# A change to a kernel

A Trainium2 kernel in raw Bass. Each change is traced through the code before it is run; then its result is given, and at the end why.

## The inputs

From the reference program:

~~~python
D_MODEL = 1024
BATCH = 1
SEQ = 256
DEPTH = 2
CHUNK = 64
N_MIXERS = 2
N_LAYERS_A = (DEPTH + 1) // 2
N_LAYERS_B = DEPTH // 2
A_HEADS = 8
A_HEAD_DIM = 64
A_V_DIM = 2 * A_HEAD_DIM
Q_BLOCK = 128
T5_BUCKETS = 32
T5_MAX_DIST = 1024
B_HEADS = 16
B_HEAD_DIM = D_MODEL // B_HEADS
LEFT_CHUNKS = 8
BAND = (LEFT_CHUNKS + 1) * CHUNK
MAX_REL = 256
N_EXPERTS = 16
N_GROUPS = 4
E_PER_GROUP = N_EXPERTS // N_GROUPS
TOPK_GROUPS = 1
TOP_K = 2
D_FF_EXPERT = 512
NORM_EPS = 1e-6
NEG_INF = -1e30
DEPTH_2 = 1
GRID_W = 64
CTX_LEN = 256
HEAD_DIM = 64
EPS = 1e-6
A_WIDTH = D_MODEL // 4
A_HEADS_2 = A_WIDTH // HEAD_DIM
A_CHUNK = 128
B_WIDTH = D_MODEL // 2
B_HEADS_2 = B_WIDTH // HEAD_DIM
B_KV_HEADS = 2
B_GROUP = B_HEADS_2 // B_KV_HEADS
B_KV_WIDTH = B_KV_HEADS * HEAD_DIM
ROPE_AXIS_DIM = HEAD_DIM // 2
ROPE_BASE = 10000.0
C_WIDTH = D_MODEL // 4
C_HEADS = C_WIDTH // HEAD_DIM
C_CHUNK = 64
MIX_WIDTH = A_WIDTH + B_WIDTH + C_WIDTH
OFF_B = 2 * A_WIDTH
OFF_KV = OFF_B + B_WIDTH
def setup_inputs(seed=0):
    out = dict(first_inputs(seed))
    for name, value in second_inputs(seed + 1).items():
        if name != "x":
            out[name + "_2"] = value
    return out
def setup_inputs(seed=0):
    import zlib
    import numpy as np
    out = dict(_drawn_inputs(seed))
    spreads = {}
    factors = {'norm_mix_g': 4.008,
     'a_q_gain': 5.161,
     'a_k_gain': 3.963,
     'a_subln_g': 2.673,
     'b_q_gain': 8.0,
     'b_k_gain': 8.0,
     'b_rel_bias': 4.716,
     'ctx_2': 4.488,
     'b_mod_2': 3.204,
     'norm1_w_2': 8.0,
     'b_s_2': 8.0,
     'q_norm_w_2': 8.0,
     'k_norm_w_2': 8.0,
     'hgrn_norm_w_2': 8.0,
     'norm2_w_2': 4.99,
     'b_grp_2': 7.396,
     'b_exp_2': 45.439}
    for name, (base, spread) in spreads.items():
        noise = np.random.default_rng([zlib.crc32(name.encode()), seed]).standard_normal(out[name].shape)
        drawn = base * np.exp(spread * noise) if base else spread * noise
        out[name] = __import__('jax').numpy.asarray(drawn.astype(out[name].dtype))
    for name, factor in factors.items():
        out[name] = (out[name] * factor).astype(out[name].dtype)
    return out
~~~

## The kernel

This version passes the check below. Parts that the changes do not touch are left out, as marked.

~~~python
from contextlib import ExitStack
import math
import numpy as np
import concourse.bass as bass
from concourse import mybir
F32 = mybir.dt.float32
I32 = mybir.dt.int32
U32 = mybir.dt.uint32
ALU = mybir.AluOpType
ACT = mybir.ActivationFunctionType
AX = mybir.AxisListType
P = 128
D = 1024
KT = D // P
S = 256
TT = S // P
# ... lines 17 to 22 left out
HEAD = 64
EPS = 1e-6
NEG = -1e30
FAR = -3e38
LAMBDA_INIT = 0.8 - 0.6 * math.exp(-0.3 * 0)
SUB = 16
NSUB = S // SUB
# ... lines 30 to 33 left out
GROUPS = 4
# ... lines 35 to 37 left out
V_GAIN = 216
GAIN_AQ, GAIN_AK, GAIN_BQ, GAIN_BK, GAIN_Q2, GAIN_K2, GAIN_O2, GAIN_SUB = range(V_GAIN, V_GAIN + 8)
N_VEC = V_GAIN + 8
C_ID, C_FLIP, C_TRI, C_ONE = 0, 128, 256, 384
C_SEL = 512
# ... lines 43 to 49 left out
N_CST = C_MOD + 4
C2_SPREAD = 0
# ... lines 52 to 60 left out
    for sl in range(16):
# ... lines 62 to 77 left out
    same = p[:, None] // SUB == p[None, :] // SUB
# ... lines 79 to 91 left out
def make_turn():
    at = {}
    def turn(sem, n=1):
        at[sem.name] = at.get(sem.name, 0) + n
        return at[sem.name]
    return turn
def program(nc, x, c, ada_w, ada_b, norm_mix_g, norm_ffn_g, t5_bias, a_w_qkv, a_q_gain, a_k_gain, a_lambda,
# ... lines 99 to 102 left out
    with ExitStack() as ctx:
        def sb(name, shape, dt=F32):
            return ctx.enter_context(nc.sbuf_tensor(name, shape, dt))
        def sem(name):
            return ctx.enter_context(nc.semaphore(name))
        ring = [sb(f"ring{s}", [P, KT * CHUNK]) for s in range(NSLOT)]
        xT = sb("xT", [P, KT, S])
        hh = sb("hh", [P, KT, 2 * S])
        sq = sb("sq", [P, KT * S])
        cst, cst2 = sb("cst", [P, N_CST]), sb("cst2", [32, N_CST2])
        vec = sb("vec", [P, N_VEC])
        csil = sb("csil", [P, KT, 32])
        modrow = sb("modrow", [P, CHUNK])
        mod = sb("mod", [P, 3, N_MOD])
        modc = sb("modc", [P, 2 * KT])
        gain1, gain2 = sb("gain1", [P, 3, KT]), sb("gain2", [P, 3, KT])
        gainc = sb("gainc", [P, KT])
        qscale = sb("qscale", [P, 4])
        rt, rstd = sb("rt", [P, S]), sb("rstd", [P, S])
        rw, rb = sb("rw", [P, KT, 16]), sb("rb", [P, 16])
# ... lines 123 to 129 stand in the diff
            n = int(np.prod(shape))
            v = arena[:, at:at + n]
            if len(shape) == 2:
                v = v.rearrange("p (a b) -> p a b", a=shape[0])
            elif len(shape) == 3:
                v = v.rearrange("p (a b c) -> p a b c", a=shape[0], b=shape[1])
            elif len(shape) == 4:
                v = v.rearrange("p (a b c d) -> p a b c d", a=shape[0], b=shape[1], c=shape[2])
            return v
        vecrow = view(0, 2, P)
        t5row = arena[0:8, 256:768]
        lamrow = arena[0:1, 768:1024]
        lamtmp = arena[0:1, 1024:1160]
        bucket = arena[0:32, 1160:1672]
        t5b = arena[0:32, 1672:1680]
# ... lines 145 to 152 stand in the diff
        hid, hidT = view(3072, FF), view(3584, FT, 2 * SLOTS)
        gate_act = sq[:, 0:FF]
        y_sel = view(4096, D)
        pick = view(5120, TT, 2 * SLOTS)
        pick_g = view(5376, TT, 2 * SLOTS)
        spread_g = view(5632, S)
        slot_of, gate_of = view(5888, TT, 130), view(6148, TT, 130)
        r0 = 6408
        ctx_tok = view(7300, TT, D)
        ws = view(9348, 4, P)
        bs = arena[0:1, 9860:10372]
        cT = view(10372, KT, S)
# ... lines 165 to 171 stand in the diff
        bsub, lks, qq = view(2056, 2, 2, S), view(3080, 2, 2, S), view(4104, 2, 2, S)
        sc, dm = view(5128, 2, P), view(10752, 4, P)
# ... lines 174 to 179 stand in the diff
        nlk = hh[:, :, S:2 * S]
        lnb = sq[:, :].rearrange("p (a b c) -> p a b c", a=2, b=2)
        oT = hh[:, :, S:2 * S]
        ymix = hh[:, :, 0:S]
        def K(at, n=P, rows=P):
            return cst[0:rows, at:at + n]
        ident, ones = K(C_ID), K(C_ONE)
        bank = [ctx.enter_context(nc.psum_tensor(f"bank{i}", [P, 512], F32)) for i in range(2)]
        pair = [ctx.enter_context(nc.psum_tensor(f"pair{i}", [P, 2, 512], F32)) for i in range(2)]
        b = [bank[0][:, :], bank[1][:, :], pair[0][:, 0, :], pair[0][:, 1, :], pair[1][:, 0, :], pair[1][:, 1, :]]
# ... lines 190 to 194 left out
        t5_row, t5_out, bias_in = sem("t5_row"), sem("t5_out"), sem("bias_in")
        l2_in, out_done = sem("l2_in"), sem("out_done")
        full = [sem(f"slot_full{s}") for s in range(NSLOT)]
        dve_step, act_step = sem("dve_step"), sem("act_step")
        eps_ready, turned, vec_ready, csil_ready = sem("eps_ready"), sem("turned"), sem("vec_ready"), sem("csil_ready")
        x_ready, mod_rows, modrow_ready = sem("x_ready"), sem("mod_rows"), sem("modrow_ready")
        mod_cols, mod_ready = sem("mod_cols"), sem("mod_ready")
# ... lines 202 to 204 left out
        qk_proj, raw_ready, rs_ready, bc_ps, norm_ready = (sem(n) for n in ("qk_proj", "raw_ready", "rs_ready", "bc_ps", "norm_ready"))
        v_proj, v_ready, flip_ps, bias_ready = (sem(n) for n in ("v_proj", "v_ready", "flip_ps", "bias_ready"))
        scores_ps, s_added, max_ready, exp_ready, prob_ready = (sem(n) for n in ("scores_ps", "s_added", "max_ready", "exp_ready", "prob_ready"))
        turn_ps, probT_ready, pv_ps, o_ready = (sem(n) for n in ("turn_ps", "probT_ready", "pv_ps", "o_ready"))
# ... lines 209 to 213 left out
        prod_ready, sc_ps, sc_ready, dm_ready = (sem(n) for n in ("prod_ready", "sc_ps", "sc_ready", "dm_ready"))
# ... lines 215 to 242 left out
        MOD_QK, MOD_ATTN = (range(4, 12), range(20, 28)), (range(12, 20), range(28, 36))
# ... lines 244 to 312 left out
        def _(sp):
# ... lines 314 to 339 left out
            def experts(l):
                E, M = EXPERTS[l], MOE[l]
# ... lines 342 to 377 left out
            sp.dma_start(bias[:, 0:8, :], bass.AP(t5_dram.tensor, 0, [[1, P], [512, 8], [1, S]])).then_inc(bias_in, 16)
# ... lines 379 to 383 left out
            sp.dma_start(bias[:, :, :], bass.AP(b_rel_bias.tensor, 1, [[1, P], [513, 16], [1, S]])).then_inc(bias_in, 16)
# ... lines 385 to 387 left out
            after_experts(1, moe_at[1])
            for n in range(moe_at[1] + NSLOT, moe_at[2]):
                load(n)
            experts(2)
            for t in range(TT):
# ... lines 393 to 398 stand in the diff
        def cols(t):
            return slice(t * P, (t + 1) * P)
        def half(m):
            return slice(m * HEAD, (m + 1) * HEAD)
        def mod_columns(g):
            l, n = divmod(g, 12)
# ... lines 405 to 412 left out
        def update_bank(d, hp, tile):
            return b[2 * tile + hp] if d == 0 else b[6 + hp] if tile == 1 else b[hp]
# ... lines 415 to 423 left out
        def route_layout(E):
            at, r = r0, {}
# ... lines 426 to 443 left out
        def _(pe):
            turn = make_turn()
            mm = nc.tensor.matmul
            def chunk_in(n):
                s = slot_of_chunk(n)
                pe.wait_ge(full[s], turn(full[s], 16))
                return R8[s]
# ... lines 451 to 456 left out
            def mod_turn(g):
                o, width = mod_columns(g)
                pe.wait_ge(modrow_ready, g + 1)
                if g >= 1:
                    pe.wait_ge(mod_ready, g)
# ... lines 462 to 470 left out
            def qkv(l):
                at = qkv_at[l]
                pe.wait_ge(h_ready, turn(h_ready))
                def project(sl):
                    if sl % 4 == 0:
                        project.w = chunk_in(at[sl // 4])
                    for k in range(KT):
                        last = mm(b[sl % 2][:, 0:S], project.w[:, k, cols(sl % 4)], hh[:, k, 0:S],
                                  start=(k == 0), stop=(k == KT - 1))
                    last.then_inc(qk_proj, 1)
                def sums(sl):
                    pe.wait_ge(raw_ready, turn(raw_ready))
                    last = mm(b[2][0:32, 0:S], K(C_SEL + 32 * sl, 32), sq[:, (sl % 8) * S:(sl % 8 + 1) * S],
                              start=(sl == 0), stop=(sl == 15))
                    if sl == 15:
                        last.then_inc(ssq_ps, 1)
                project(0)
                for sl in range(1, 16):
                    project(sl)
                    sums(sl - 1)
                    if sl % 2 == 1:
                        mod_products(MOD_QK[l][sl // 2], b[3])
                    else:
# ... lines 494 to 531 stand in the diff
                def transposes(u):
                    qt = u % TT
                    pe.wait_ge(prob_ready, turn(prob_ready))
                    if u >= 1:
# ... lines 536 to 542 stand in the diff
                    if h >= 1:
                        pe.wait_ge(o_ready, 8 * l + h)
                    wide = P // maps
                    for m in range(maps):
                        rows = slice(m * wide, (m + 1) * wide)
                        for kt in range(TT):
                            last = mm(b[7][rows, kt * P:S], v_tok[:, kt, h * P + m * wide:h * P + (m + 1) * wide],
# ... lines 550 to 558 stand in the diff
                    if u % 2 == 0 and u >= 2:
                        mod_turn(MOD_ATTN[l][u // 2 - 1])
                    if u % TT == TT - 1:
                        values(u // TT)
                mod_turn(MOD_ATTN[l][-1])
                pe.wait_ge(o_ready, turn(o_ready, 8))
                if l == 0:
                    for h in range(8):
                        last = mm(b[6][0:16, 0:S], K(C_SEL8 + 16 * h, 16), sq[:, h * S:(h + 1) * S],
                                  start=(h == 0), stop=(h == 7))
                    last.then_inc(ssq_ps, 1)
                    pe.wait_ge(rs_ready, turn(rs_ready))
                    for h in range(8):
                        if h >= 2:
                            pe.wait_ge(norm_ready, turn(norm_ready))
                        at2 = C2_SPREAD + P * h
                        mm(b[4 + h % 2][:, 0:S], cst2[0:16, at2:at2 + P], rstd[0:16, :],
                           start=True, stop=True).then_inc(bc_ps, 1)
                    pe.wait_ge(norm_ready, turn(norm_ready, 2))
# ... lines 578 to 588 left out
            def route(l):
                E = EXPERTS[l]
# ... lines 591 to 677 left out
            def hybrid():
# ... lines 679 to 727 left out
                mm(b[7][0:32, :], K(C_SEL, 32), sq[:, 4 * S:6 * S], start=True, stop=True).then_inc(ssq_ps, 1)
                pe.wait_ge(rs_ready, turn(rs_ready))
                for j in range(4):
                    at2 = C2_SPREAD + P * j
                    last = mm(b[j // 2][:, j % 2 * S:(j % 2 + 1) * S], cst2[0:32, at2:at2 + P], rstd[0:32, :],
                              start=True, stop=True)
                    if j % 2 == 1:
                        last.then_inc(bc_ps, 1)
                mm(b[2], cst2[0:32, C2_SPREAD:C2_SPREAD + P], sq[0:32, 6 * S:8 * S], start=True, stop=True).then_inc(bc_ps, 1)
                for g in range(3):
                    pe.wait_ge(norm_ready, turn(norm_ready))
                    if g < 2:
                        last = mm(b[g], K(C_ROT), q2[:, 2 * g:2 * g + 2, :], start=True, stop=True)
                    else:
                        last = mm(b[2][:, 0:S], K(C_ROT), k2[:, 0:S], start=True, stop=True)
                    last.then_inc(bc_ps, 1)
                pe.wait_ge(norm_ready, turn(norm_ready, 3))
                for g in range(2):
                    mm(b[2 + g], K(C_DUP + P * g), k2, start=True, stop=True).then_inc(bc_ps, 1)
                pe.wait_ge(norm_ready, turn(norm_ready, 2))
# ... lines 748 to 763 stand in the diff
                    if hd >= 2:
                        pe.wait_ge(o_ready, 16 + hd - 1)
                    for kt in range(4):
                        last = mm(b[4 + hd % 2][half(hd % 2), 0:S], vb[:, kt, half(hd // 4)], pT2[:, kt, :],
# ... lines 768 to 776 stand in the diff
                pe.wait_ge(o_ready, 24)
                pe.wait_ge(decays_ready, 2)
                for n in range(4):
                    for kt in range(4):
                        last = nc.tensor.transpose(b[n][:, cols(kt)], LK[:, n // 2, n % 2, cols(kt)], ident)
                    last.then_inc(keys_turned, 1)
                pe.wait_ge(key_tok_ready, 4)
                for d in range(2):
                    for hp in range(2):
                        for c in range(TT):
                            for m in range(2):
                                at5 = (d * 2 + hp) * HEAD
                                last = mm(b[5][half(m), at5:at5 + HEAD], key_tok[:, d, hp, TT + c, half(m)],
                                          vh[:, TT + c, half(2 * hp + m)], start=(c == 0), stop=(c == TT - 1))
                last.then_inc(keys_turned, 1)
                def updates(d, tile):
                    for hp in range(2):
                        for m in range(2):
                            last = mm(update_bank(d, hp, tile)[half(m), :], key_tok[:, d, hp, tile, half(m)],
                                      v_spread[:, tile, 2 * hp + m, :], start=True, stop=True)
# ... lines 797 to 800 left out
                updates(1, 1)
                pe.wait_ge(state_ready, 1)
                for q in range(2 * SUB):
                    d, i = divmod(q, SUB)
                    if q == 10:
                        pe.wait_ge(state_ready, NSUB // 2 + 1)
# ... lines 807 to 818 stand in the diff
                    own = slice(j * SUB, (j + 1) * SUB)
                    for hp in range(2):
                        for m in range(2):
# ... lines 822 to 827 stand in the diff
                        pe.wait_ge(dmT_ready, w - 1)
                    for n in range(4):
                        last = nc.tensor.transpose((b[2], b[0])[w % 2][:, cols(n)], dm[:, n, :], ident)
                    last.then_inc(dm_ps, 1)
                for w in range(len(UNITS)):
                    turn_scores(w)
                for hp in range(2):
                    pe.wait_ge(dmT_ready, 2 * hp + 2)
                    for t in range(TT):
                        for m in range(2):
                            for d in range(2):
                                last = mm(b[7][half(m), hp * S + t * P:hp * S + (t + 1) * P], vh[:, t, half(2 * hp + m)],
# ... lines 840 to 845 left out
                pe.wait_ge(rs_ready, turn(rs_ready))
                for j in range(2):
                    at2 = C2_SPREAD + P * j
                    last = mm(b[5][:, j * S:(j + 1) * S], cst2[0:32, at2:at2 + P], rstd[0:32, :], start=True, stop=True)
                last.then_inc(bc_ps, 1)
# ... lines 851 to 854 left out
            nc.tensor.transpose(b[0][:, P:N_VEC], vecrow[0:rest, 1, :], K(C_ID, rest, rest)).then_inc(vec_ps, 1)
# ... lines 856 to 859 left out
            mm(b[6][:, 0:1], K(C_ONE, P, 1), lamtmp[:, 132:133], start=True, stop=True).then_inc(lam_bc, 1)
# ... lines 861 to 864 left out
            pe.wait_ge(mod_ready, len(MOD_START))
# ... lines 866 to 884 left out
        def _(act):
# ... lines 886 to 889 left out
            def root(src, dst, n, rows=P):
                fn(dst, src, ACT.Sqrt, bias=eps[0:rows, :], scale=1.0 / n).then_inc(rt_ready, 1)
# ... lines 892 to 895 left out
            def mod_copy(g, bank):
                act.wait_ge(mod_rows, g + 1)
                fn(modrow[:, :], bank, ACT.Copy).then_inc(modrow_ready, 1)
            def qkv(l):
                for sl in range(16):
                    act.wait_ge(qk_proj, turn(qk_proj))
                    fn(raw[:, sl, :], b[sl % 2][:, 0:S], ACT.Copy)
                    fn(sq[:, (sl % 8) * S:(sl % 8 + 1) * S], b[sl % 2][:, 0:S], ACT.Square).then_inc(raw_ready, 1)
                    if sl % 2 == 1:
                        mod_copy(MOD_QK[l][sl // 2], b[3])
                act.wait_ge(ssq_ps, turn(ssq_ps))
                root(b[2][0:32, 0:S], rt[0:32, :], HEAD, 32)
                for n in range(2):
                    for t in range(TT):
                        act.wait_ge(v_proj, turn(v_proj))
                        fn(v_tok[:, t, n * 512:(n + 1) * 512], b[t], ACT.Copy).then_inc(v_ready, 1)
            def attention(l):
                maps = 1 if l == 0 else 2
                def exps(u):
# ... lines 915 to 928 stand in the diff
                    fn(probT[:, 0:qt + 1, 0:maps, cols(qt)],
                       b[6][:, 0:(qt + 1) * maps * P].rearrange("p (k m q) -> p k m q", k=qt + 1, m=maps),
                       ACT.Copy).then_inc(probT_ready, 1)
                    if qt == TT - 1:
                        act.wait_ge(pv_ps, turn(pv_ps))
                        last = fn(oT[:, h, :], b[7][:, 0:S], ACT.Copy)
# ... lines 935 to 940 left out
            def route(l):
# ... lines 942 to 945 left out
                for n in range(4):
                    act.wait_ge(h_turned, turn(h_turned))
                    fn(h_tok[:, n // 2, n % 2 * 512:(n % 2 + 1) * 512], b[n], ACT.Copy).then_inc(h_tok_ready, 1)
                if l == 2:
                    act.wait_ge(gap_ready, 1)
                    fn(route_gap_exp, route_gap, ACT.Exp).then_inc(gap_exp, 1)
            def experts(l):
# ... lines 953 to 956 left out
                fn(x_sel[:, 0:4, :], b[0].rearrange("p (k s) -> p k s", k=4), ACT.Copy).then_inc(M["sel_a"], 1)
                with act.Fori(0, n) as i:
# ... lines 959 to 963 left out
                    fn(x_sel[:, 0:4, :], b[0].rearrange("p (k s) -> p k s", k=4), ACT.Copy).then_inc(M["sel_a"], 1)
                    act.wait_ge(M["hid_turned"], i + 1)
                    fn(hidT, b[4].rearrange("p (f s) -> p f s", f=FT), ACT.Copy).then_inc(M["hidT_ready"], 1)
                    act.wait_ge(M["down_a"], i + 1)
                    fn(y_sel[:, 0:512], b[5], ACT.Copy).then_inc(M["y_a"], 1)
                act.wait_ge(M["added"], n * 4 + 2)
            def hybrid():
                for n in range(4):
                    act.wait_ge(turned, turn(turned))
                    fn(cT[:, 2 * n:2 * n + 2, :], b[1 + n].rearrange("p (k t) -> p k t", k=2), ACT.Copy).then_inc(act_step, 1)
                norm(xT[:, :, :])
                act.wait_ge(h_ready, 5)
                act.wait_ge(act_step, 4)
                norm(cT)
                for idx, (n, part) in enumerate(PARTS):
# ... lines 979 to 988 left out
                    elif name in ("zf", "zb"):
                        last = fn(z[:, int(name == "zb"), num, :], o, ACT.Copy)
                    elif name == "vb":
                        last = fn(vb[:, num, :], o[:, 0:P], ACT.Copy)
                    else:
                        last = fn((q2 if name == "q" else vh)[:, num, :], o[:, 0:S], ACT.Copy)
                    last.then_inc(in_ready, 1)
                act.wait_ge(turned, turn(turned))
                fn(wsT, b[4].rearrange("p (h t) -> p h t", h=4), ACT.Copy).then_inc(in_ready, 1)
                act.wait_ge(vm_sums, 1)
                fn(vm_stat[:, 8:16], vm_stat[:, 0:8], ACT.Sqrt, bias=eps[:, :], scale=1.0 / HEAD).then_inc(vm_rt, 1)
                act.wait_ge(in_ready, len(PARTS))
                fn(sq[:, 0:4 * S], q2.rearrange("p j t -> p (j t)"), ACT.Square).then_inc(raw_ready, 1)
                fn(sq[:, 4 * S:6 * S], k2, ACT.Square).then_inc(raw_ready, 1)
                act.wait_ge(ssq_ps, turn(ssq_ps))
                root(b[6][0:32, 0:S], rt[0:32, :], HEAD, 32)
# ... lines 1005 to 1017 stand in the diff
                        act.wait_ge(pv_ps, turn(pv_ps))
                        fn(ymix[half(hd % 2), 2 + hd // 2, :], b[4 + hd % 2][half(hd % 2), 0:S], ACT.Copy).then_inc(o_ready, 1)
                zz = z.rearrange("p a b t -> p (a b t)")
                act.wait_ge(norm_ready, 16 + 8 + 16 + 8)
                fn(sq[:, :], zz, ACT.Abs).then_inc(act_step, 1)
                act.wait_ge(act_step, 5)
                fn(sq[:, :], sq[:, :], ACT.Exp, scale=-1.0).then_inc(act_step, 1)
                act.wait_ge(act_step, 6)
                fn(sq[:, :], sq[:, :], ACT.Ln, bias=1.0).then_inc(ln_ready, 1)
                act.wait_ge(log_ready, 1)
                fn(qq.rearrange("p a b t -> p (a b t)"), bsub.rearrange("p a b t -> p (a b t)"), ACT.Exp).then_inc(decays_ready, 1)
                fn(decay, step, ACT.Exp)
                fn(zz, zz, ACT.Exp).then_inc(decays_ready, 1)
                for n in range(4):
                    act.wait_ge(keys_turned, n + 1)
                    fn(key_tok[:, n // 2, n % 2], b[n].rearrange("p (t k) -> p t k", t=4), ACT.Copy).then_inc(key_tok_ready, 1)
                for q in range(2 * SUB):
                    act.wait_ge(arg_ready, q + 1)
# ... lines 1036 to 1042 stand in the diff
                    act.wait_ge(dm_ps, w + 1)
                    if w >= 2:
                        act.wait_ge(out_ps, 2)
                    fn(dmT[:, w % 2], (b[2], b[0])[w % 2].rearrange("p (n t) -> p n t", n=4), ACT.Copy).then_inc(dmT_ready, 1)
                act.wait_ge(o2_ready, 1)
                fn(osq, o2, ACT.Square).then_inc(o_ready, 1)
# ... lines 1049 to 1052 left out
            fn(t5row, b[5][0:8, :], ACT.Copy).then_inc(t5_row, 1)
            act.wait_ge(vec_ready, 1)
            fn(csil[:, :, 0:N_COND], vec[:, V_C:V_C + N_COND * KT].rearrange("p (a k) -> p k a", k=KT),
               ACT.Silu).then_inc(csil_ready, 1)
            act.wait_ge(lam_step, 1)
            fn(lamtmp[:, 130:132], lamtmp[:, 128:130], ACT.Exp).then_inc(lam_exp, 1)
            for n in range(4):
                act.wait_ge(turned, turn(turned))
                fn(xT[:, 2 * n:2 * n + 2, :], b[1 + n].rearrange("p (k t) -> p k t", k=2), ACT.Copy).then_inc(x_ready, 1)
# ... lines 1062 to 1077 left out
            for n in range(4):
                act.wait_ge(turned, turn(turned))
                fn(sq[:, n * 512:(n + 1) * 512], b[n], ACT.Copy).then_inc(out_tok, 1)
# ... lines 1081 to 1091 left out
        def _(dve):
            turn = make_turn()
            steps = [0]
            tt, ts, stt = nc.vector.tensor_tensor, nc.vector.tensor_scalar, nc.vector.scalar_tensor_tensor
            def then(ins):
                steps[0] += 1
                ins.then_inc(dve_step, 1)
                dve.wait_ge(dve_step, steps[0])
            def mod_add(g):
# ... lines 1101 to 1106 left out
                tt(mod[:, l, 4 * n:4 * n + 4], o[:, :, 0], vec[:, v:v + 4], ALU.add).then_inc(mod_ready, 1)
                dve.wait_ge(mod_ready, g + 1)
                if n == 3:
                    then(stt(gain1[:, l, :], mod[:, l, SC1:SC1 + KT], 1.0, vec[:, V_MIX[l]:V_MIX[l] + KT],
                             ALU.add, ALU.mult))
                    if l == 2:
                        then(stt(gainc[:, :], modc[:, SC1:SC1 + KT], 1.0, vec[:, V_NORM1:V_NORM1 + KT],
                                 ALU.add, ALU.mult))
                if n == 9:
                    then(stt(gain2[:, l, :], mod[:, l, SC2:SC2 + KT], 1.0, vec[:, V_FFN[l]:V_FFN[l] + KT],
                             ALU.add, ALU.mult))
            def norm(src, at, gain, shift):
                dve.wait_ge(rt_ready, turn(rt_ready))
                then(nc.vector.reciprocal(rstd[:, :], rt[:, :]))
                xn = sq[:, :].rearrange("p (k t) -> p k t", k=KT)
                then(tt(xn, src, rstd[:, :].unsqueeze(1).broadcast_to([P, KT, S]), ALU.mult))
                for k in range(KT):
                    last = ts(hh[:, k, at:at + S], xn[:, k, :], gain[:, k:k + 1], shift[:, k:k + 1], ALU.mult, ALU.add)
                last.then_inc(h_ready, 1)
            def head_norms(rows):
                dve.wait_ge(rt_ready, turn(rt_ready))
                nc.vector.reciprocal(rstd[0:rows, :], rt[0:rows, :]).then_inc(rs_ready, 1)
            def qkv(l):
# ... lines 1130 to 1165 stand in the diff
                        last = stt(p0, p1, stat[:, n, 7:8], p0, ALU.mult, ALU.add)
                    else:
                        ts(p0, p0, stat[:, n, 6:7], None, ALU.mult)
# ... lines 1169 to 1177 stand in the diff
                mod_add(MOD_ATTN[l][-1])
                if l == 0:
                    head_norms(16)
                    for h in range(8):
                        dve.wait_ge(bc_ps, turn(bc_ps))
                        stt(oT[:, h, :], oT[:, h, :], qscale[:, 3:4], b[4 + h % 2][:, 0:S],
                            ALU.mult, ALU.mult).then_inc(norm_ready, 1)
            def add_out(l):
                for c in range(KT):
                    dve.wait_ge(out_proj, turn(out_proj))
                    stt(xT[:, c, :], b[2 + c % 4][:, 0:S], mod[:, l, G1 + c:G1 + c + 1], xT[:, c, :],
                        ALU.mult, ALU.add).then_inc(x_attn, 1)
# ... lines 1190 to 1194 left out
            def choose(l, sel, number):
                E = EXPERTS[l]
# ... lines 1197 to 1199 left out
                wide = r["gmask"].unsqueeze(3).broadcast_to([P, TT, GROUPS, E // GROUPS])
# ... lines 1201 to 1212 left out
                tt(route_mask(l), r["hot"][0], r["hot"][1], ALU.add).then_inc(mask_ready, 1)
                dve.wait_ge(mask_ready, turn(mask_ready))
            def route(l):
                E, M = EXPERTS[l], MOE[l]
# ... lines 1217 to 1274 left out
                ts(nit[:, 0:1], r["most"], E / 2.0, E / 2.0, ALU.mult, ALU.add).then_inc(n_ready, 1)
# ... lines 1276 to 1314 left out
            def hybrid():
# ... lines 1316 to 1320 left out
                nc.vector.tensor_reduce(vm_stat[:, 0:8], by_head(vm_sq), AX.X, ALU.add).then_inc(vm_sums, 1)
# ... lines 1322 to 1329 left out
                nc.vector.reciprocal(rstd[0:32, :], rt[0:32, :]).then_inc(rs_ready, 1)
                two = lambda a: a.rearrange("p (j t) -> p j t", j=2)
                for g in range(3):
                    dve.wait_ge(bc_ps, turn(bc_ps))
# ... lines 1334 to 1336 left out
                    else:
                        last = stt(k2, k2, vec[:, GAIN_K2:GAIN_K2 + 1], b[2], ALU.mult, ALU.mult)
                    last.then_inc(norm_ready, 1)
                dve.wait_ge(norm_ready, turn(norm_ready, 16 + 8 + 16 + 3))
                for g in range(3):
                    dve.wait_ge(bc_ps, turn(bc_ps))
                    n = 2 if g < 2 else 1
                    a = q2[:, 2 * g:2 * g + 2, :] if g < 2 else k2[:, 0:S].unsqueeze(1)
                    rot = b[g][:, 0:n * S].rearrange("p (j t) -> p j t", j=n)
                    tmp = sq[:, 0:n * S].rearrange("p (j t) -> p j t", j=n)
                    table = lambda at: K(at, S).unsqueeze(1).broadcast_to([P, n, S])
                    then(tt(tmp, rot, table(C_SIN), ALU.mult))
                    then(tt(a, a, table(C_COS), ALU.mult))
                    tt(a, a, tmp, ALU.add).then_inc(norm_ready, 1)
                    dve.wait_ge(norm_ready, turn(norm_ready))
                for g in range(2):
                    dve.wait_ge(bc_ps, turn(bc_ps))
# ... lines 1354 to 1368 stand in the diff
                then(stt(nlk, z8, 0.0, l8, ALU.max, ALU.add))
                then(stt(z8, z8, 0.0, l8, ALU.min, ALU.subtract))
                one = cst[:, C_ONE:C_ONE + 1].broadcast_to([P, S])
                then(nc.vector.memset(bpad[:, 0, :, 0:1], 0.0))
                then(nc.vector.memset(bpad[:, 1, :, S:S + 1], 0.0))
                then(nc.vector.memset(epad[:, 0, :, S:S + 1], 0.0))
                then(nc.vector.memset(epad[:, 1, :, 0:1], 0.0))
                for hp in range(2):
                    scan = nc.vector.tensor_tensor_scan
                    then(scan(bpad[:, 0, hp, 1:S + 1], one, z[:, 0, hp, 0:S], 0.0, ALU.mult, ALU.add))
                    then(scan(bpad[:, 1, hp, S - 1::-1], one, z[:, 1, hp, S - 1::-1], 0.0, ALU.mult, ALU.add))
                    then(scan(epad[:, 0, hp, S - 1::-1], one, z[:, 0, hp, 2 * S - 1:S - 1:-1], 0.0, ALU.mult, ALU.add))
                    then(scan(epad[:, 1, hp, 1:S + 1], one, z[:, 1, hp, S:2 * S], 0.0, ALU.mult, ALU.add))
# ... lines 1382 to 1402 left out
                def args(q):
                    d, i = divmod(q, SUB)
                    if q >= 4:
                        dve.wait_ge(sc_ps, q - 3)
# ... lines 1407 to 1409 left out
                    tt(pr, bsub[:, d].rearrange("p b (j t) -> p (b j) t", t=SUB)[:, :, seen],
                       key.broadcast_to([P, 2 * NSUB, seen.stop - seen.start]), ALU.add).then_inc(arg_ready, 1)
                def advance(d, n):
# ... lines 1413 to 1416 left out
                    for hp in range(2):
                        at = j % (NSUB // 2) * HEAD
# ... lines 1419 to 1438 left out
                dve.wait_ge(sc_ready, 1)
                for w, (hp, d) in enumerate(UNITS):
# ... lines 1441 to 1445 left out
                    tt(dm.rearrange("p n (j s) -> p n j s", s=SUB), own, mask, ALU.mult).then_inc(dm_ready, 1)
                dve.wait_ge(out_ps, 3)
                then(tt(o2, o2, b[3].rearrange("p (j t) -> p j t", j=2), ALU.add))
                tt(o2, o2, b[7].rearrange("p (j t) -> p j t", j=2), ALU.add).then_inc(o2_ready, 1)
                head_norms(32)
                dve.wait_ge(bc_ps, turn(bc_ps))
# ... lines 1452 to 1458 left out
            nc.vector.tensor_reduce(lamtmp[:, 128:130], lamtmp[:, 0:2 * HEAD].rearrange("p (n d) -> p n d", n=2),
                                    AX.X, ALU.add).then_inc(lam_step, 1)
            dve.wait_ge(vec_ps, 1)
            nc.vector.tensor_copy(vec[:, :], b[0][:, 0:N_VEC]).then_inc(vec_ready, 1)
# ... lines 1463 to 1469 left out
            ts(nlam[:, :], b[6][:, 0:1], -LAMBDA_INIT, None, ALU.add).then_inc(lam_step, 1)
# ... lines 1471 to 1507 left out
~~~

## The check

Each version is built for the chip and then run in the instruction-level simulator with its race detector on. The run must end, and the outputs must be finite and agree with the reference within bounds. A version can fail by a data race, a semaphore race, a deadlock, NaN or inf, wrong values, a read of memory that it has not written, or a refusal by the build. The simulator fills memory that was never written with NaN and refuses most reads of bytes that still belong to an earlier tile. The race detector takes semaphore waits and drains, with what follows from them, as order. Queue order serves between TensorE's matmuls and transposes, except in the row-tile case below; on another engine it does not order a compute instruction's write after an earlier compute instruction's read, whatever the distance. It also counts as data races, when nothing orders them, two engines on one PSUM bank and 32-partition quadrant, reads included; two matmuls from different row tiles of one tiling mode into one bank and quadrant; and two Pool instructions in which different Q7 cores both read or both write the same 16 partitions, the cores being counted from each operand's start partition. A wait on an engine's compute instruction covers its earlier compute instructions. Most reads of SBUF or PSUM bytes last written under another tensor's name are refused, padding included.

## Change 1, to the kernel above

~~~diff
--- before.py
+++ after.py
@@ -123,7 +123,7 @@
         rw2, rb2 = sb("rw2", [P, KT, 36]), sb("rb2", [P, 36])
         eps = sb("eps", [P, 1])
         nlam = sb("nlam", [P, 1])
-        stat = sb("stat", [P, 2, 8])
+        stat = sb("stat", [P, 4, 8])
         nit = sb("nit", [P, 2], I32)
         arena = sb("arena", [P, 13448])
         def view(at, *shape):
@@ -145,8 +145,7 @@
         raw = view(0, 16, S)
         v_tok = view(4096, TT, D)
         bias = view(6144, 16, S)
-        s_sb = view(10240, 2, 2, S)
-        prob = view(11264, 2, 2, S)
+        s_sb = view(10240, 4, 2, S)
         probT = view(12288, 2, 2, S)
         h_tok = view(0, TT, D)
         x_sel = view(2048, KT, 2 * SLOTS)
@@ -165,7 +164,7 @@
         uT, vm = view(0, 2, S), view(512, TT, S)
         q2, k2, vb = view(1024, 4, S), view(2048, 512), view(2560, 4, P)
         wsT = view(3072, 4, P)
-        p2, pT2 = view(3584, 2, 512), view(4608, 4, S)
+        p2, pT2 = view(8704, 4, 512), view(4608, 4, S)
         qh, vh, gs = view(5632, 2, S), view(6144, 4, S), view(7168, 2, S)
         z = view(11400, 2, 2, 2 * S)
         bpad, epad = view(0, 2, 2, 257), view(1028, 2, 2, 257)
@@ -174,6 +173,7 @@
         key_tok = view(8704, 2, 2, 4, P)
         step, decay = view(11264, 2, 2, NSUB), view(11328, 2, 2, NSUB)
         dmT = view(0, 2, 4, P)
+        sc_rows = arena[0:64, 1024:1536]
         kd = view(7680, 2, 512)
         o2, osq = view(7680, 2, S), view(8192, 2, S)
         LK = z
@@ -393,6 +393,8 @@
                 sp.wait_ge(out_tok, 2 * (t + 1))
                 sp.dma_start(out[0, t * P:(t + 1) * P, :], sq[:, t * D:(t + 1) * D]).then_inc(out_done, 16)
             sp.wait_ge(out_done, 16 * TT)
+        score_bank = lambda u: b[2 + u % 4].rearrange("p (m k) -> p m k", m=2)
+        score2_bank = lambda u: b[(0, 1, 6, 7)[u % 4]]
         sums = (b[7], b[4])
         R8 = [ring[s][:, :].rearrange("p (k n) -> p k n", k=KT) for s in range(NSLOT)]
         R4 = [ring[s][:, :].rearrange("p (k n) -> p k n", k=FT) for s in range(NSLOT)]
@@ -494,38 +496,42 @@
                         mod_turn(MOD_QK[l][sl // 2 - 1])
                 sums(15)
                 mod_turn(MOD_QK[l][-1])
-                for n in range(2):
-                    w = chunk_in(at[4 + n])
-                    for t in range(TT):
-                        if n == 1:
-                            pe.wait_ge(v_ready, turn(v_ready))
-                        for k in range(KT):
-                            last = mm(b[t], hh[:, k, cols(t)], w[:, k, :], start=(k == 0), stop=(k == KT - 1))
-                        last.then_inc(v_proj, 1)
-                pe.wait_ge(bias_in, turn(bias_in, 16))
-                pe.wait_ge(mod_ready, MOD_QK[l][-1] + 1)
-                flips = 4 * (l + 1)
-                for n in range(flips):
+                flips = l + 1
+                def flip(n):
                     if n >= 2:
                         pe.wait_ge(bias_ready, turn(bias_ready))
                     mm(b[6 + n % 2], K(C_FLIP), bias[:, 2 * n:2 * n + 2, :], start=True, stop=True).then_inc(flip_ps, 1)
-                pe.wait_ge(rs_ready, turn(rs_ready))
-                for sl in range(16):
-                    if sl >= 2:
-                        pe.wait_ge(norm_ready, turn(norm_ready))
-                    at2 = C2_SPREAD + P * sl
-                    mm(b[4 + sl % 2][:, 0:S], cst2[0:32, at2:at2 + P], rstd[0:32, :],
-                       start=True, stop=True).then_inc(bc_ps, 1)
-                pe.wait_ge(norm_ready, turn(norm_ready, 2))
+                for g in range(4):
+                    n, t = divmod(g, TT)
+                    if t == 0:
+                        w = chunk_in(at[4 + n])
+                    if n == 1:
+                        pe.wait_ge(v_ready, turn(v_ready))
+                    for k in range(KT):
+                        last = mm(b[t], hh[:, k, cols(t)], w[:, k, :], start=(k == 0), stop=(k == KT - 1))
+                    last.then_inc(v_proj, 1)
+                    if g == 0:
+                        pe.wait_ge(bias_in, turn(bias_in, 16))
+                        pe.wait_ge(mod_ready, MOD_QK[l][-1] + 1)
+                        pe.wait_ge(rs_ready, turn(rs_ready))
+                    for f in range(flips):
+                        flip(flips * g + f)
+                    for sl in range(4 * g, 4 * g + 4):
+                        if sl >= 4:
+                            pe.wait_ge(norm_ready, turn(norm_ready))
+                        at2 = C2_SPREAD + P * sl
+                        mm(b[2 + sl % 4][:, 0:S], cst2[0:32, at2:at2 + P], rstd[0:32, :],
+                           start=True, stop=True).then_inc(bc_ps, 1)
+                pe.wait_ge(norm_ready, turn(norm_ready, 4))
                 pe.wait_ge(bias_ready, turn(bias_ready, 2))
                 pe.wait_ge(v_ready, turn(v_ready, 2))
             def attention(l):
                 def scores(u):
                     h, qt = divmod(u, TT)
-                    if u >= 2:
-                        pe.wait_ge(s_added, turn(s_added))
+                    if u >= 4:
+                        pe.wait_ge(s_added, 16 * l + u - 3)
                     for m in range(2):
-                        last = mm(pair[u % 2][:, m, 0:P * (qt + 1)], raw[half(m), h, cols(qt)],
+                        last = mm(score_bank(u)[:, m, 0:P * (qt + 1)], raw[half(m), h, cols(qt)],
                                   raw[half(m), 8 + h, 0:P * (qt + 1)], start=True, stop=True)
                     last.then_inc(scores_ps, 1)
                 maps = 1 if l == 0 else 2
@@ -536,7 +542,7 @@
                         pe.wait_ge(probT_ready, 16 * l + u)
                     for kt in range(qt + 1):
                         for m in range(maps):
-                            last = nc.tensor.transpose(b[6][:, cols(kt * maps + m)], prob[:, u % 2, m, cols(kt)], ident)
+                            last = nc.tensor.transpose(b[6][:, cols(kt * maps + m)], s_sb[:, u % 4, m, cols(kt)], ident)
                     last.then_inc(turn_ps, 1)
                 def values(h):
                     pe.wait_ge(probT_ready, 16 * l + 2 * h + 2)
@@ -550,9 +556,10 @@
                                       probT[:, kt, m, kt * P:S], start=(kt == 0), stop=(kt == TT - 1))
                     last.then_inc(pv_ps, 1)
                 scores(0)
+                scores(1)
                 for u in range(16):
-                    if u < 15:
-                        scores(u + 1)
+                    if u < 14:
+                        scores(u + 2)
                     if u % 2 == 1:
                         mod_products(MOD_ATTN[l][u // 2], b[1])
                     transposes(u)
@@ -748,16 +755,16 @@
                 pe.wait_ge(ymix_ready, 1)
                 def scores(u):
                     hd, qt = divmod(u, TT)
-                    if u >= 2:
-                        pe.wait_ge(exp_ready, 32 + u - 1)
-                    mm(b[u % 2], q2[half(hd % 2), hd // 2, cols(qt)], kd[half(hd % 2), hd // 4, :],
+                    if u >= 4:
+                        pe.wait_ge(exp_ready, 32 + u - 3)
+                    mm(score2_bank(u), q2[half(hd % 2), hd // 2, cols(qt)], kd[half(hd % 2), hd // 4, :],
                        start=True, stop=True).then_inc(scores_ps, 1)
                 def transposes(u):
                     pe.wait_ge(prob_ready, turn(prob_ready))
                     if u >= 2:
                         pe.wait_ge(probT_ready, 32 + u - 1)
                     for kt in range(4):
-                        last = nc.tensor.transpose(b[2 + u % 2][:, cols(kt)], p2[:, u % 2, cols(kt)], ident)
+                        last = nc.tensor.transpose(b[2 + u % 2][:, cols(kt)], p2[:, u % 4, cols(kt)], ident)
                     last.then_inc(turn_ps, 1)
                 def values(hd):
                     pe.wait_ge(probT_ready, 32 + 2 * hd + 2)
@@ -768,9 +775,10 @@
                                   start=(kt == 0), stop=(kt == 3))
                     last.then_inc(pv_ps, 1)
                 scores(0)
+                scores(1)
                 for u in range(16):
-                    if u < 15:
-                        scores(u + 1)
+                    if u < 14:
+                        scores(u + 2)
                     transposes(u)
                     if u % TT == TT - 1:
                         values(u // TT)
@@ -807,12 +815,8 @@
                         updates(1, 0)
                     pe.wait_ge(prod_ready, q + 1)
                     prod = sq[:, q % 4 * 512:(q % 4 + 1) * 512]
-                    for hp in range(2):
-                        for t in range(TT):
-                            at5 = ((d * 2 + hp) * TT + t) * 32 + i
-                            last = mm(b[5][:, at5:at5 + 17:16], prod[:, hp * S + t * P:hp * S + (t + 1) * P],
-                                      K(C_SEL, 2), start=True, stop=True)
-                    last.then_inc(sc_ps, 1)
+                    mm(b[5][32 * d:32 * d + 32, :], K(C_SEL + 32 * i, 32), prod, start=(i == 0), stop=(i == SUB - 1)
+                       ).then_inc(sc_ps, 1)
                     if q >= 1:
                         pe.wait_ge(state_ready, d * (NSUB - 1) + i + 1)
                     j = sub_chunk(d, i)
@@ -822,6 +826,10 @@
                             last = mm(b[4 - d][half(m), hp * S + own.start:hp * S + own.stop], state[half(m), d, hp, i, :],
                                       qq[half(m), d, hp, own], start=True, stop=True)
                 last.then_inc(out_ps, 1)
+                pe.wait_ge(act_step, 7)
+                for n in range(4):
+                    last = nc.tensor.transpose(b[6][:, n * 64:(n + 1) * 64], sc_rows[:, cols(n)], K(C_ID, 64, 64))
+                last.then_inc(sc_ps, 1)
                 def turn_scores(w):
                     pe.wait_ge(dm_ready, w + 1)
                     if w >= 2:
@@ -915,14 +923,16 @@
                     act.wait_ge(max_ready, turn(max_ready))
                     wide = P * (u % TT + 1)
                     for m in range(2):
-                        last = fn(prob[:, u % 2, m, 0:wide], s_sb[:, u % 2, m, 0:wide], ACT.Exp,
-                                  bias=stat[:, u % 2, m:m + 1], accum_out=stat[:, u % 2, 2 + m:3 + m])
+                        sc_ = s_sb[:, u % 4, m, 0:wide]
+                        last = fn(sc_, sc_, ACT.Exp, bias=stat[:, u % 4, m:m + 1],
+                                  accum_out=stat[:, u % 4, 2 + m:3 + m])
                     last.then_inc(exp_ready, 1)
                 exps(0)
+                exps(1)
                 for u in range(16):
                     h, qt = divmod(u, TT)
-                    if u < 15:
-                        exps(u + 1)
+                    if u < 14:
+                        exps(u + 2)
                     if u % 2 == 1:
                         mod_copy(MOD_ATTN[l][u // 2], b[1])
                     act.wait_ge(turn_ps, turn(turn_ps))
@@ -1005,13 +1015,14 @@
                 root(b[7][0:32, :], sq[0:32, 6 * S:8 * S], HEAD, 32)
                 def exps(u):
                     act.wait_ge(max_ready, turn(max_ready))
-                    fn(p2[:, u % 2, :], b[u % 2], ACT.Exp, bias=stat[:, u % 2, 0:1],
-                       accum_out=stat[:, u % 2, 2:3]).then_inc(exp_ready, 1)
+                    fn(p2[:, u % 4, :], score2_bank(u), ACT.Exp, bias=stat[:, u % 4, 0:1],
+                       accum_out=stat[:, u % 4, 2:3]).then_inc(exp_ready, 1)
                 exps(0)
+                exps(1)
                 for u in range(16):
                     hd, qt = divmod(u, TT)
-                    if u < 15:
-                        exps(u + 1)
+                    if u < 14:
+                        exps(u + 2)
                     act.wait_ge(turn_ps, turn(turn_ps))
                     fn(pT2[:, :, cols(qt)], b[2 + u % 2].rearrange("p (k q) -> p k q", k=4), ACT.Copy).then_inc(probT_ready, 1)
                     if qt == TT - 1:
@@ -1036,7 +1047,12 @@
                     pr = prod_of(q)
                     fn(pr, pr, ACT.Exp).then_inc(prod_exp, 1)
                 act.wait_ge(sc_ps, 2 * SUB)
-                fn(sc.rearrange("p a b -> p (a b)"), b[5][:, 0:256], ACT.Copy).then_inc(sc_ready, 1)
+                fn(sc_rows, b[5][0:64, :], ACT.Copy).then_inc(act_step, 1)
+                act.wait_ge(sc_ps, 2 * SUB + 1)
+                for d in range(2):
+                    last = fn(sc[:, d, :].rearrange("p (n m i) -> p n m i", n=4, m=2),
+                              b[6][:, 0:256].rearrange("p (n d i m) -> p n d m i", n=4, d=2, i=SUB)[:, :, d], ACT.Copy)
+                last.then_inc(sc_ready, 1)
                 act.wait_ge(out_ps, 1)
                 fn(o2, b[4].rearrange("p (j t) -> p j t", j=2), ACT.Copy).then_inc(act_step, 1)
                 for w in range(len(UNITS)):
@@ -1130,36 +1146,39 @@
                 for g in MOD_QK[l]:
                     mod_add(g)
                 head_norms(32)
-                flips = 4 * (l + 1)
-                for n in range(flips):
-                    dve.wait_ge(flip_ps, turn(flip_ps))
-                    nc.vector.tensor_copy(bias[:, 2 * n:2 * n + 2, :],
-                                          b[6 + n % 2].rearrange("p (h j) -> p h j", h=2)).then_inc(bias_ready, 1)
-                dve.wait_ge(bias_ready, turn(bias_ready, flips))
-                then(nc.vector.memset(bias[0:64, 0:2 * flips, P + 64:S], NEG))
-                for sl in range(16):
-                    dve.wait_ge(bc_ps, turn(bc_ps))
-                    gain = qscale[:, l:l + 1] if sl < 8 else vec[:, GAIN_AK + 2 * l:GAIN_AK + 2 * l + 1]
-                    stt(raw[:, sl, :], raw[:, sl, :], gain, b[4 + sl % 2][:, 0:S], ALU.mult, ALU.mult).then_inc(norm_ready, 1)
+                flips = l + 1
+                for g in range(4):
+                    for n in range(flips * g, flips * (g + 1)):
+                        dve.wait_ge(flip_ps, turn(flip_ps))
+                        nc.vector.tensor_copy(bias[:, 2 * n:2 * n + 2, :],
+                                              b[6 + n % 2].rearrange("p (h j) -> p h j", h=2)).then_inc(bias_ready, 1)
+                    for sl in range(4 * g, 4 * g + 4):
+                        dve.wait_ge(bc_ps, turn(bc_ps))
+                        gain = qscale[:, l:l + 1] if sl < 8 else vec[:, GAIN_AK + 2 * l:GAIN_AK + 2 * l + 1]
+                        stt(raw[:, sl, :], raw[:, sl, :], gain, b[2 + sl % 4][:, 0:S], ALU.mult, ALU.mult).then_inc(norm_ready, 1)
+                dve.wait_ge(bias_ready, turn(bias_ready, 4 * flips))
+                then(nc.vector.memset(bias[0:64, 0:8 * flips, P + 64:S], NEG))
             def attention(l):
                 def maxima(u):
                     h, qt = divmod(u, TT)
-                    wide, n = P * (qt + 1), u % 2
+                    wide, n = P * (qt + 1), u % 4
+                    if u >= 4:
+                        dve.wait_ge(turn_ps, 16 * l + u - 3)
                     dve.wait_ge(scores_ps, turn(scores_ps))
                     by_key = slice(P - qt * P, S)
                     if l == 0:
                         bb = bias[:, h, by_key].unsqueeze(1).broadcast_to([P, 2, wide])
                     else:
                         bb = bias[:, 2 * h:2 * h + 2, by_key]
-                    tt(s_sb[:, n, :, 0:wide], pair[n][:, :, 0:wide], bb, ALU.add).then_inc(s_added, 1)
+                    tt(s_sb[:, n, :, 0:wide], score_bank(u)[:, :, 0:wide], bb, ALU.add).then_inc(s_added, 1)
                     dve.wait_ge(s_added, turn(s_added))
                     then(nc.vector.tensor_reduce(stat[:, n, 4:6], s_sb[:, n, :, 0:wide], AX.X, ALU.max))
                     ts(stat[:, n, 0:2], stat[:, n, 4:6], -1.0, None, ALU.mult).then_inc(max_ready, 1)
                 def weights(u):
-                    wide, n = P * (u % TT + 1), u % 2
+                    wide, n = P * (u % TT + 1), u % 4
                     dve.wait_ge(exp_ready, turn(exp_ready))
                     then(nc.vector.reciprocal(stat[:, n, 6:8], stat[:, n, 2:4]))
-                    p0, p1 = prob[:, n, 0, 0:wide], prob[:, n, 1, 0:wide]
+                    p0, p1 = s_sb[:, n, 0, 0:wide], s_sb[:, n, 1, 0:wide]
                     if l == 0:
                         then(tt(stat[:, n, 7:8], stat[:, n, 7:8], nlam[:, :], ALU.mult))
                         then(ts(p0, p0, stat[:, n, 6:7], None, ALU.mult))
@@ -1169,9 +1188,10 @@
                         last = ts(p1, p1, stat[:, n, 7:8], None, ALU.mult)
                     last.then_inc(prob_ready, 1)
                 maxima(0)
+                maxima(1)
                 for u in range(16):
-                    if u < 15:
-                        maxima(u + 1)
+                    if u < 14:
+                        maxima(u + 2)
                     weights(u)
                     if u % 2 == 1 and u >= 3:
                         mod_add(MOD_ATTN[l][u // 2 - 1])
@@ -1354,15 +1374,16 @@
                     nc.vector.tensor_copy(kd[:, g, :], b[2 + g]).then_inc(norm_ready, 1)
                 def maxima(u):
                     dve.wait_ge(scores_ps, turn(scores_ps))
-                    then(nc.vector.tensor_reduce(stat[:, u % 2, 4:5], b[u % 2], AX.X, ALU.max))
-                    ts(stat[:, u % 2, 0:1], stat[:, u % 2, 4:5], -1.0, None, ALU.mult).then_inc(max_ready, 1)
+                    then(nc.vector.tensor_reduce(stat[:, u % 4, 4:5], score2_bank(u), AX.X, ALU.max))
+                    ts(stat[:, u % 4, 0:1], stat[:, u % 4, 4:5], -1.0, None, ALU.mult).then_inc(max_ready, 1)
                 maxima(0)
+                maxima(1)
                 for u in range(16):
-                    if u < 15:
-                        maxima(u + 1)
+                    if u < 14:
+                        maxima(u + 2)
                     dve.wait_ge(exp_ready, turn(exp_ready))
-                    then(nc.vector.reciprocal(stat[:, u % 2, 6:7], stat[:, u % 2, 2:3]))
-                    ts(p2[:, u % 2, :], p2[:, u % 2, :], stat[:, u % 2, 6:7], None, ALU.mult).then_inc(prob_ready, 1)
+                    then(nc.vector.reciprocal(stat[:, u % 4, 6:7], stat[:, u % 4, 2:3]))
+                    ts(p2[:, u % 4, :], p2[:, u % 4, :], stat[:, u % 4, 6:7], None, ALU.mult).then_inc(prob_ready, 1)
                 dve.wait_ge(ln_ready, 1)
                 z8 = z.rearrange("p a b (h t) -> p (a b h) t", h=2)
                 l8 = sq[:, :].rearrange("p (n t) -> p n t", n=8)
~~~

### Trace

1. Hunks in order.
- `stat` grows to [P,4,8].
- `prob` is removed; `s_sb` becomes four slots, arena 10240..12288.
- `p2` becomes four slots at 8704..10752; `sc_rows` is new, arena[0:64, 1024:1536].
- `score_bank(u)` = b[2+u%4], so b[2..5]; `score2_bank(u)` = b[0], b[1], b[6], b[7].
- PE `qkv`: V projection, flips and spreads interleave in four groups; spreads go to b[2+sl%4]; waits on `v_ready`, `bias_in`, `mod_ready`, `rs_ready`, `norm_ready` move.
- PE `attention`: `scores` writes `score_bank`, waits `s_added` 16l+u-3, runs two ahead; transposes read `s_sb`.
- PE `hybrid`: the same with `score2_bank`, `exp_ready` 32+u-3, `p2` slot u%4.
- PE scan: one accumulating matmul per q into b[5][32d:32d+32]; four new transposes into b[6] after `act_step` 7.
- ACT: exp in place in `s_sb`, two ahead; hybrid exp from `score2_bank`; copy b[5] to `sc_rows`, then b[6] to `sc`.
- DVE: `qkv` interleaved, memset moved last; `maxima` gains a `turn_ps` wait; slots u%4.

2. PE `qkv`, counts and banks. For l=0, flips 0..3 wait `bias_ready` twice plus the closing 2, total 4; l=1 gives 6+2=8, as DVE increments. `norm_ready`: 12 turns plus 4 = 16. Spread sl=4 into b[2] waits 1, the DVE read of sl=0; sl=15 into b[5] waits 12, the read of sl=11. Does spread 0 overwrite b[2] while ACT's `root(b[2][0:32...` reads it? `rs_ready` follows `rt_ready`, which that root increments. b[3] was read by `mod_copy`, covered by `mod_ready` MOD_QK[l][-1]+1. V group 2 into b[0] waits `v_ready` 1, group 3 waits 2. Flip n only waits on DVE copy n-2, which waits on earlier PE work, so no cycle forms.

3. Moved memset. DVE queues it before `maxima(0)` through `then`, and after `bias_ready` reaches the full count; PE's flip reads of `bias` precede via `flip_ps`. Ordered.

4. `score_bank` row tiles. The old target was `pair[u % 2][:, m, ...]`. `pair` is [P,2,512] fp32, so m=0 and m=1 were separate 2 KiB banks. The new target is `b[2 + u % 4].rearrange("p (m k) -> p m k", m=2)`: one bank, m=0 in columns 0..255, m=1 in columns 256..511. The loop is `mm(score_bank(u)[:, m, 0:P * (qt + 1)], raw[half(m), h, cols(qt)], raw[half(m), 8 + h, ...])`. For m=0 both operands start at partition 0 with K=64; for m=1 they start at partition 64. The Trainium skill, "TensorE: Matmul & The Clock Gate", states that the row tile position follows the operands' start partition, so these are row tiles 0 and 64 of the same tiling mode. Both write all 128 output partitions, so all four quadrants. At l=0, u=0: m=0 writes b[2] columns 0..127, m=1 writes b[2] columns 256..383. Is there any wait between them? The loop body holds only `last = mm(...)`, and only the last carries `then_inc(scores_ps, 1)`. The Trainium skill, "PSUM — Partial Sum Buffer", says different row tiles must not access one bank at once and that software has to synchronise them; disjoint columns do not help. The check counts exactly this pair as a data race, and queue order is excluded across row tiles. The fault stands, on every trip of layer 0 and layer 1.

5. Values in that bank. The m=1 matmul with `start=True` clears the bits of the whole bank but not the data; m=0 is a finished single matmul, so its columns survive. Width 256 fits each half. No separate value fault.

6. Bank reuse in `attention`. u=4 into b[2] waits `s_added` 1, the DVE add of u=0; u=15 into b[5] waits 12, the add of u=11. For l=1, u=4 waits 17. First uses u=0..3 follow the closing `norm_ready` wait. b[1] for `mod_products`, b[6] and b[7] do not overlap b[2..5].

7. `s_sb` reuse. `maxima(4)` writes slot 0 after `turn_ps` 1, the transposes of u=0, which followed `prob_ready` and `exp_ready`. Cycle? DVE reaches `maxima(4)` in trip u=2, after `weights(0)` and `weights(1)`; PE's `transposes(0)` needs only `prob_ready` 1. PE's `scores(4)` in trip 2 needs `s_added` 1, long given. `exps(u+2)` needs `maxima(u+2)`, which needs turn u-2. No deadlock. `accum_out` slot reuse by `exps(4)` follows `max_ready` from `maxima(4)`, whose increment covers DVE's earlier `weights(0)`.

8. Hybrid scores. One matmul per u; parity of hd sets the row tile. u=0 (hd 0) and u=4 (hd 2) share b[0], ordered by `exp_ready` 33. u=2, 3 (hd 1) go to b[6], b[7] with no wait of their own; ACT's roots on b[6] and b[7] precede the `rs_ready` wait already passed by PE, though the DVE lines that tie the second root are left out. `exps(4)` overwrites `p2` slot 0: ACT has waited `turn_ps` for u=0 and 1 in trips 0 and 1. `p2` at 8704..10752 overlaps `ctx_tok`, `ws`, `bs`, `cT`, read earlier, and sits past `kd` (7680..8704); `key_tok` reuses it after `keys_turned`, later than all transposes. The last readers of `bs` and `cT` are left out.

9. Scan scores. `act_step` is 4 after the `cT` copies, 6 after Abs and Exp, and the `sc_rows` copy makes 7; the `o2` copy moves to 8, and any wait on that count lies in omitted lines. Group d=0 uses quadrant 0 of b[5], d=1 quadrant 1, each opened by `start=(i == 0)`. The contents of `C_SEL` are left out; the rearrange `(n d i m)` gives 4·2·16·2 = 256 columns, matching the four 64-wide transposes. `sc_rows` overlaps `bpad` and `epad`, consumed before the products, and lies beyond `dmT` (0..1024). `sc_ps` reaches 33 after the transposes, as ACT waits. b[6] as update bank is read by `advance`, whose waits are partly unseen; this lies far after step 4.

10. Weighing. Step 4 is certain on every schedule and arrives at the first `scores(0)` of layer 0; the `qkv` changes before it closed in steps 2 and 3. The open points in steps 8 and 9 come later and are only possible. The forecast is a data race: two row tiles writing b[2] with nothing ordering them.

Verdict before the run: it fails with a data race (chance of passing: 4 in 100).

### Result

The version failed with a data race.

~~~text
PsumBankConflict: PSUM bank conflict (core 0): PE WRITE(pair0) and the earlier PE WRITE(pair0) both use PSUM bank 2, partitions 0-31, and nothing orders them: the earlier instruction is PE instruction #369 and engine PE is only synchronized with PE instructions through #368. PSUM collision: two Tensor Engine matmuls from different row tiles (stationary operands at SBUF partitions 0 and 64, tiling mode 64x128) write the same PSUM bank quadrant (partitions 0-127 and 0-127) without ordering. The PE array runs different row tiles of one tiling mode concurrently; on trn2 this is NRT error 1004 (PSUM_COLLISION) at 4 or more fp32 columns per matmul and silently wrong sums at 1-2 columns.
Prior Instruction I-999 :  PE Matmult wait:S[v_ready]>=4 out=[dt.float32@pair0_set:[[1024, 128], [1, 128]]] in=[dt.float32@arena_set+2048:[[13448, 64], [1, 128]], dt.float32@arena_set:[[13448, 64], [1, 128]]] start_tensor_calc=True stop_tensor_calc=True tile_size=(64, 128) tile_position=(0, 0) 
Current Instruction I-1000 :  PE Matmult out=[dt.float32@pair0_set+256:[[1024, 128], [1, 128]]] in=[dt.float32@arena_set+862720:[[13448, 64], [1, 128]], dt.float32@arena_set+860672:[[13448, 64], [1, 128]]] start_tensor_calc=True stop_tensor_calc=True tile_size=(64, 128) tile_position=(64, 0)  update:S[scores_ps]++1
~~~

## Trying a fix

Step 4 found it: `score_bank` puts both `m` in one bank. The message's PE WRITE(pair0) twice in bank 2 is I-999 at position (0, 0) and I-1000 at (64, 0), offset 256. A repair can give each row tile its own bank; `pair` does, with reuse waiting on `s_added`.

~~~diff
--- before.py
+++ after.py
@@ -394,5 +394,5 @@
                 sp.dma_start(out[0, t * P:(t + 1) * P, :], sq[:, t * D:(t + 1) * D]).then_inc(out_done, 16)
             sp.wait_ge(out_done, 16 * TT)
-        score_bank = lambda u: b[2 + u % 4].rearrange("p (m k) -> p m k", m=2)
+        score_bank = lambda u: pair[u % 2][:, :, 0:S]
         score2_bank = lambda u: b[(0, 1, 6, 7)[u % 4]]
         sums = (b[7], b[4])
@@ -529,6 +529,6 @@
                 def scores(u):
                     h, qt = divmod(u, TT)
-                    if u >= 4:
-                        pe.wait_ge(s_added, 16 * l + u - 3)
+                    if u >= 2:
+                        pe.wait_ge(s_added, 16 * l + u - 1)
                     for m in range(2):
                         last = mm(score_bank(u)[:, m, 0:P * (qt + 1)], raw[half(m), h, cols(qt)],
~~~

Each bank of `pair` now takes one row tile. `scores(u)` waits for the add of u-2, which is count 16l+u-1, before it reuses the two banks. `scores(u + 2)` needs only `maxima(u)`, already queued before `weights(u)`, so no cycle appears. The lookahead of two and the four `s_sb` slots stay. The remaining risk is a second fault that the first one hid, in the hybrid reuse of `p2` or the scan's `sc_rows`, where some readers are left out. Chance of passing: 82 in 100.

The patched version passed the check.

The run confirms that separate banks for the two row tiles clear the message and that nothing else fails the check; the patched version was not run on a chip. The patch cures the fault. Separate banks are not the only repair: a semaphore wait between the two matmuls would order them too. The patch gives up the four score slots in `attention`: the scores still use `b[2]` to `b[5]`, but each `u` takes two of these banks, so `scores(u)` now waits for the add of u-2 instead of u-4. The issue order two ahead, the four `s_sb` slots and the four hybrid banks stay. No other printed place needs the same mend.

## Why change 1 failed

The rule comes from the Trainium skill, "PSUM — Partial Sum Buffer": different row tiles must not access one bank at the same time, and software must order them. Before the change, the m index of `pair[u % 2][:, m, ...]` gave each half its own 2 KiB bank.

A chip would be harmed too: that page reports error 1004 from 4 fp32 columns up, and these writes have 128 or 256 (not run on a chip).

The trace in hindsight. Step 4 decided it, with the right pair, bank and trip. The trace named no second fault, and the patched version showed none. Steps 8 and 9 rested on left-out lines: the second root's tie to DVE, the last readers of `bs` and `cT`, the contents of `C_SEL`, the last readers of `bpad` and `epad`, whether anything waits on `act_step` 8, and the waits of `advance`. Step 2's cover of b[3] by `mod_ready` also runs through omitted lines. The patched version keeps all that code unchanged, and its pass settles these doubts for the check only. The bank mapping and the wait recounted in step 6 are what the patch replaced.

To carry over. When a change packs matmul outputs that had separate PSUM banks into column halves of one bank, compare the start partitions of their operands. Matmuls from different row tiles of one tiling mode need separate banks or quadrants, or a semaphore wait or an explicit drain that covers the earlier matmul, since queue order and disjoint columns do not order them.
